# A change to a kernel

A Trainium2 kernel in raw Bass. Each change is traced through the code before it is run; then its result is given, and at the end why.

## The inputs

From the reference program:

~~~python
D_MODEL = 1024
BATCH = 1
SEQ = 256
DEPTH = 2
GRID_W = 64
CTX_LEN = 256
N_HEADS = 8
Q_LORA = 256
KV_LORA = 128
QK_NOPE = 64
QK_ROPE = 32
V_HEAD = 64
ATT_WIDTH = N_HEADS * V_HEAD
ATT_SCALE = (QK_NOPE + QK_ROPE) ** -0.5
ROPE_BASE = 10000.0
Q_BLOCK = 128
FOURIER_WIDTH = 256
POOL_WINDOWS = (2, 4, 8, 16)
POOL_GROUP = 64
POOL_WIDTH = POOL_GROUP * len(POOL_WINDOWS)
N_BRANCH = 3
IN_WIDTH = Q_LORA + KV_LORA + QK_ROPE + FOURIER_WIDTH + POOL_WIDTH + N_BRANCH * D_MODEL
SPLITS = (Q_LORA, Q_LORA + KV_LORA, Q_LORA + KV_LORA + QK_ROPE,
          Q_LORA + KV_LORA + QK_ROPE + FOURIER_WIDTH,
          Q_LORA + KV_LORA + QK_ROPE + FOURIER_WIDTH + POOL_WIDTH)
PEER_HEADS = 8
N_KEYS = 128
N_EXPERTS = N_KEYS * N_KEYS
PEER_QDIM = 256
PEER_TOPK = 16
TOKEN_BLOCK = 128
EPS = 1e-6
DEPTH_2 = 1
HEAD_DIM = 64
ATT_WIDTH_2 = D_MODEL // 2
RWKV_WIDTH = D_MODEL - ATT_WIDTH_2
ATT_HEADS = ATT_WIDTH_2 // HEAD_DIM
RWKV_HEADS = RWKV_WIDTH // HEAD_DIM
AAA_LORA = 64
def setup_inputs(seed=0):
    out = dict(first_inputs(seed))
    for name, value in second_inputs(seed + 1).items():
        if name != "x":
            out[name + "_2"] = value
    return out
def setup_inputs(seed=0):
    import zlib
    import numpy as np
    out = dict(_drawn_inputs(seed))
    spreads = {}
    factors = {'ctx': 3.729,
     'b_mod': 3.685,
     'norm1_g': 5.989,
     'norm2_g': 4.273,
     'b_gate': 8.0,
     'q_norm_g': 8.0,
     'kv_norm_g': 8.0,
     'pool_scale': 7.913,
     'final_g': 2.793,
     'norm1_g_2': 4.937,
     'q_norm_g_2': 8.0,
     'k_norm_g_2': 8.0,
     'w_decay_up_2': 7.856,
     'k_k_2': 5.664,
     'k_a_2': 4.375,
     'lnx_g_2': 8.0,
     'lnx_b_2': 33.274,
     'norm2_g_2': 8.0,
     'peer_w_query_2': 3.573,
     'peer_sub_keys1_2': 3.729,
     'peer_sub_keys2_2': 3.695,
     'peer_u_2': 4.027,
     'peer_v_2': 3.595}
    for name, (base, spread) in spreads.items():
        noise = np.random.default_rng([zlib.crc32(name.encode()), seed]).standard_normal(out[name].shape)
        drawn = base * np.exp(spread * noise) if base else spread * noise
        out[name] = __import__('jax').numpy.asarray(drawn.astype(out[name].dtype))
    for name, factor in factors.items():
        out[name] = (out[name] * factor).astype(out[name].dtype)
    return out
~~~

## The kernel

This version passes the check below. Parts that the changes do not touch are left out, as marked.

~~~python
import math
import numpy as np
import concourse.bass as bass
import concourse.mybir as mybir
from contextlib import ExitStack
F32 = mybir.dt.float32
U32 = mybir.dt.uint32
I32 = mybir.dt.int32
ALU = mybir.AluOpType
ACT = mybir.ActivationFunctionType
AX = mybir.AxisListType.X
M, AD, SU = ALU.mult, ALU.add, ALU.subtract
# ... lines 13 to 60 left out
    return {k: np.ascontiguousarray(v.reshape(128, -1), dtype=np.float32) for k, v in c.items()}
GROUP0 = ("zeros", "ident", "iota")
GROUP1 = ("cos", "sin", "pool", "rcos", "rsin")
GROUP2 = ("dist", "lcnt", "tri", "msk", "sel", "selT", "hblk")
# ... lines 65 to 71 stand in the diff
GK = 16
LAG = GK + 2
NEXT = 128
class Ring:
# ... lines 76 to 82 left out
        self.i, self.n, self.at, self.ap = i, n, at, ap
class Mem:
    def __init__(self, arena, *ranges):
        self.arena, self.free = arena, [list(r) for r in ranges]
# ... lines 87 to 102 left out
class Walk:
    def __init__(self, e, K):
        self.e, self.K, self.S = e, K, K.S
        self.got, self.put, self.known, self.latest, self.before = {}, {}, {}, None, None
        self.uses = [0] * 8
        self.rings = {k: Ring(v) for k, v in RINGS.items()}
        self.ring = self.rings["wide"]
        self.slots = {k: Ring(v) for k, v in SLOTS.items()}
        self.slot = self.slots["three"]
# ... lines 112 to 117 stand in the diff
            self.known[sem.name] = value
    def next(self, sem, n=1):
        self.got[sem.name] = self.got.get(sem.name, 0) + n
        return sem, self.got[sem.name]
    def inc(self, sem, n=1):
        self.put[sem.name] = self.put.get(sem.name, 0) + n
        self.before, self.latest = self.latest, (sem, self.put[sem.name])
        return sem, n
    def own(self):
        return self.latest
    def follow(self, inc):
        at = self.before if inc else self.latest
        if at:
            self.wait_ge(*at)
    def mark(self, name):
        self.K.marks[name] = self.latest
    def bank(self, ring=None):
        ring = ring or self.ring
        i = ring.ids[ring.turn % len(ring.ids)]
        ring.turn += 1
        self.uses[i] += 1
        return Bank(i, self.uses[i], self.K.psum[:, 512 * i:512 * i + 512])
    def vacant(self, b):
        return self.S.free[b.i], b.n - 1
    def full(self, b):
        return self.S.full[b.i], b.n
    def drained(self, b):
        return self.S.free[b.i], b.n
    def fill(self, b):
        self.before, self.latest = self.latest, (self.S.full[b.i], b.n)
        return self.S.full[b.i], 1
    def drain(self, b):
        self.before, self.latest = self.latest, (self.S.free[b.i], b.n)
        return self.S.free[b.i], 1
    def load(self, parts=1):
# ... lines 153 to 161 left out
    def weave(self, front, back, rate, rings=("front", "back"), slots=(None, None), done=()):
        ring, slot = self.ring, self.slot
# ... lines 164 to 192 left out
        self.ring, self.slot = ring, slot
    def run(self, stage):
        for _ in stage:
            self.units += 1
    def X(self, t):
        return self.K.XR[:, t, :] if t < 2 else self.K.CR[:, t - 2, :]
    def fence(self):
        self.next(self.S.fence_vector)
        self.next(self.S.fence_scalar)
    def settled(self):
        for sem in (self.S.fence_vector, self.S.fence_scalar):
            self.wait_ge(sem, self.got.get(sem.name, 0) or self.put.get(sem.name, 0))
# ... lines 205 to 214 left out
    def units_of(self, n):
        for _ in range(n):
            yield
    def begin(self):
# ... lines 219 to 224 stand in the diff
        yield from self.units_of(2 * len(HTs))
    def small_weights(self, l):
        pass
    def small_done(self):
        pass
    def qkv(self, l, t, z, m, QT=None, KT=None, VV=None):
        yield from self.units_of(3 * ((QT is not None) + (KT is not None)))
    def attend(self, nk, bufs, QT, kvs, AT):
        yield from self.units_of(82)
# ... lines 234 to 237 left out
    def gate_first(self, l, MX, ga, ty, AT):
        yield from self.units_of(8)
    def project(self, l, who, MX, ty):
        yield from self.units_of(4)
# ... lines 242 to 288 left out
    def prep(self, bf, d, chunks):
# ... lines 290 to 298 left out
    def main(self):
        K, A, NB = self.K, self.K.A, self.K.NB
        GR, BG, BCR, GR2 = K.GR, K.BG, K.BCR, K.GR2
        area = lambda *ranges: Mem(K.arena, *ranges)
        zrow = lambda t: K.H2[:, t, 0:928]
        zpair = lambda who: K.H2[:, 2 * who:2 * who + 2, 0:928]
        tables, gelu, gelu2 = (A["peer_down"], A["peer_up"]), ACT.Gelu_apprx_tanh, ACT.Gelu
        def temps(mem):
            return dict(qt=mem(768), kt=mem(768), kvt=mem(1024), junk=mem(256), rt=mem(3, 128), CQ=mem(2, 128), CK=mem(128))
# ... lines 308 to 312 left out
        def att_bufs(mem):
            return [mem(512) for _ in range(2)], [mem(512) for _ in range(2)], mem(512)
        m0 = area((BG, NB))
        HTc, KTc, VVc = m0(8, 256), m0(8, 256), m0(2, 512)
        after_c = BG + 5120
        QT, AFP = m0(8, 256), m0(8, 256)
        AT, FT, PL = AFP[:, 0:4, :], AFP[:, 4:6, :], AFP[:, 6:8, :]
        T0 = BG + 9216
        mx = area((GR2, BG))
        HTx, KTx, VVx = mx(8, 256), mx(8, 256), mx(2, 512)
        def mix_rest(l, who, HT, HP):
            self.small_weights(l)
            yield from self.spread(l, PL, FT, zpair(who), QT.rearrange("p (f c) n -> p f c n", c=2)[:, 0:2, :, :], QT[0:64, 4:8, :])
            self.fence()
            mem = area((T0, NB))
            yield from self.gates(l, {0: AT, 1: FT, 2: PL}, QT, [mem(256) for _ in range(3)], mem(256), HT)
            self.fence()
            yield from self.project(l, who, QT, area((T0, NB))(512))
            self.fence()
            yield from self.modulate(l, A["norm2_g"][l], 3, who, HP)
            self.fence()
        def start1():
# ... lines 335 to 341 left out
            tm = temps(area((T0, NB)))
# ... lines 343 to 349 left out
        QA, pt, HTp = pm(16, 256), peer_top(pm), pm(8, 256)
        def ctx_mix(queries):
# ... lines 352 to 354 left out
            tm = temps(area((T0, NB)))
# ... lines 356 to 358 left out
            self.small_done()
            self.fence()
            yield from self.attend(2, att_bufs(area((T0, NB))), QT, [(KTc, VVc)], AT)
            self.fence()
            yield from mix_rest(0, 1, HTc, HTc)
            yield from self.peer_q(0, 2, pt, HTc, QA)
            yield from self.peer_topk(0, 3, pt, QA)
            self.fence()
# ... lines 367 to 373 stand in the diff
            yield from self.modulate(1, A["norm1_g"][1], 0, 0, HTc)
            self.fence()
            for c0, n in ((0, 512), (512, 416)):
                yield from self.tok_major(1, c0, n, lambda i: K.H2[:, i, c0:c0 + n], (HTc,))
            self.fence()
            self.small_weights(1)
            tm = temps(area((T0, NB)))
            for t in (0, 1):
                yield from self.qkv(1, t, zrow(t), tm, QT, KTc, VVc)
            self.fence()
            yield from self.spread(1, PL, FT, zpair(0), MX.rearrange("p (f c) n -> p f c n", c=2)[:, 0:2, :, :], MX[0:64, 4:8, :])
            self.fence()
            mem = area((L1E, NB))
            yield from self.gates(1, {1: FT, 2: PL}, MX, [mem(256) for _ in range(3)] + [ga], mem(256), HTc)
        def ctx_then_x(queries):
            yield from ctx_mix(queries)
# ... lines 390 to 397 stand in the diff
        self.weave(self.gather([0, 1, 2, 3], tables, gelu, [(0, 0, 5), (0, 0, 5), (0, 1, 5), (0, 1, 5)]),
                   ctx_then_x(queries), RATE0, done=done)
        self.folded(4)
# ... lines 401 to 421 stand in the diff
        self.run(self.modulate(1, A["norm2_g"][1], 3, 0, HTc))
        self.fence()
        self.slot, self.ring = self.slots["two"], self.rings["back"]
        self.keys_there()
        queries = self.peer_q(1, 0, pt, HTc, QA)
        done = self.until(queries, (0, 0))
        blocks = (3, 4, 5, 6, 0, 1, 2)
        def queries_then_second(queries):
            yield from queries
# ... lines 431 to 438 stand in the diff
            self.second_vectors()
            yield from self.second_norm(0)
            for j in blocks:
                yield from self.z_block(0, j)
        self.second_consts()
        self.weave(self.gather([0, 1], tables, gelu, [(1, 0, 5), (1, 0, 5)]), queries_then_second(queries), RATE1, done=done)
        self.folded(6)
        self.fence()
        self.slot, self.ring = self.slots["three"], self.rings["wide"]
# ... lines 448 to 462 left out
        self.weave(recur_and_first(), self.attend2(), 2.0, rings=("step", "attend"))
# ... lines 464 to 466 left out
            self.weave(self.steps(bt % 2, bt), preps(bt + 1) if bt < 3 else iter(()), 2.25, rings=("step", "prep"))
# ... lines 468 to 476 left out
        self.slot, self.ring = self.slots["two"], self.rings["back"]
# ... lines 478 to 505 left out
class Vector(Walk):
    def tt(self, o, a, b, op, inc=None, free=False):
        if not free:
            self.follow(inc)
        self.e.tensor_tensor(o, a, b, op).then_inc(*(inc or self.inc(self.S.vec)))
    def ts(self, o, a, s1, s2, op0, op1, inc=None, free=False):
        if not free:
            self.follow(inc)
        if s2 is None:
            self.e.tensor_scalar(o, a, s1, None, op0).then_inc(*(inc or self.inc(self.S.vec)))
        else:
            self.e.tensor_scalar(o, a, s1, s2, op0, op1).then_inc(*(inc or self.inc(self.S.vec)))
    def stt(self, o, a, s, b, op0, op1, inc=None, free=False, accum=None):
        if not free:
            self.follow(inc)
        self.e.scalar_tensor_tensor(o, a, s, b, op0, op1, accum_out=accum).then_inc(*(inc or self.inc(self.S.vec)))
    def copy(self, o, a, inc=None):
        self.follow(inc)
        self.e.tensor_copy(o, a).then_inc(*(inc or self.inc(self.S.vec)))
    def red(self, o, a, op, inc=None):
        self.follow(inc)
        self.e.tensor_reduce(o, a, AX, op).then_inc(*(inc or self.inc(self.S.vec)))
    def recip(self, o, a, inc=None):
        self.follow(inc)
        self.e.reciprocal(o, a).then_inc(*(inc or self.inc(self.S.vec)))
    def memset(self, o, v, inc=None):
        self.follow(inc)
        self.e.memset(o, v).then_inc(*(inc or self.inc(self.S.vec)))
    def fence(self):
        self.e.memset(self.K.token_v, 0.0).then_inc(*self.inc(self.S.fence_vector))
        self.wait_ge(*self.next(self.S.fence_scalar))
# ... lines 537 to 542 stand in the diff
        self.wait_ge(*self.next(S.x_in, 16 * 7))
    def modvec(self, l, at, js):
        K, S = self.K, self.S
        m = 2 if l < 2 else 1
        for j in js:
            bias, md = K.arena[0:m, at + 512 * (j % 2):at + 512 * (j % 2) + 512], K.arena[0:m, at + 1024 + 512 * (j % 2):at + 1536 + 512 * (j % 2)]
            b = self.bank()
            self.wait_ge(*self.full(b))
            self.wait_ge(*self.next(S.bias_in[j % 2], 16))
            stored = self.got.get(S.mod_out[j % 2].name, 0)
            if stored:
                self.wait_ge(S.mod_out[j % 2], stored)
            self.got[S.mod_out[j % 2].name] = stored + 16
# ... lines 556 to 561 stand in the diff
        self.ts(o, o, 1.0 / w, 1e-6, M, AD, inc=self.inc(S.norm_mean))
        self.wait_ge(*self.next(S.norm_root))
        self.recip(o, o)
    def modulate(self, l, g, i0, who, HT):
        K, S = self.K, self.S
# ... lines 567 to 581 left out
    def tok_major(self, l, c0, n, dst, HTs):
        self.load()
        for i in range(2 * len(HTs)):
            b = self.bank()
            if i % 2 == 0:
                self.wait_ge(*self.full(b))
                self.copy(dst(i), b.ap[:, 0:n], inc=self.drain(b))
            yield
    def small_weights(self, l):
        self.sq = self.load(3)
    def rope(self, v, nh, t, m, turned=None):
        K = self.K
# ... lines 594 to 602 left out
        self.tt(x2, r[2], r[0], AD, inc=turned and self.inc(turned))
    def qkv(self, l, t, z, m, QT=None, KT=None, VV=None):
        K, S = self.K, self.S
        n = t % 2
        parts = ([(0, 256)] if QT is not None else []) + ([(256, 128)] if KT is not None else [])
        for c0, w in parts:
# ... lines 609 to 613 left out
        if QT is not None:
            qt = m["qt"]
            for j in range(2):
                b = self.bank()
                self.wait_ge(*self.full(b))
                self.copy(qt[:, 384 * j:384 * j + 384], b.ap[:, 0:384], inc=self.drain(b))
# ... lines 620 to 626 left out
        if KT is not None:
            kvt, kt = m["kvt"], m["kt"]
            for j in range(2):
                b = self.bank()
                self.wait_ge(*self.full(b))
                self.copy(kvt[:, 512 * j:512 * j + 512], b.ap, inc=self.drain(b))
# ... lines 633 to 644 left out
    def attend(self, nk, bufs, QT, kvs, AT):
        K, S = self.K, self.S
        rs, nm, mx = K.small[:, 16:24], K.small[:, 24:32], K.small[:, 32:40]
        PB, PT, at = bufs
# ... lines 649 to 679 left out
        K = self.K
# ... lines 681 to 717 left out
    def gate_first(self, l, MX, ga, ty, AT):
        self.load()
        for j in range(8):
            b = self.bank()
            self.wait_ge(*self.full(b))
            self.tt(ty, ga[:, j, :], b.ap[:, 0:256], M, inc=self.drain(b))
            self.tt(MX[:, j, :], MX[:, j, :], ty, AD)
            yield
    def project(self, l, who, MX, ty):
        n0, g, g_in = self.row()
        self.wait_ge(*g_in)
        for c in range(2):
            self.load()
            for i in range(2):
                b = self.bank()
                self.wait_ge(*self.full(b))
                self.tt(ty, b.ap, g[:, 512 * c:512 * c + 512], M, inc=self.drain(b))
                xs = self.X(2 * who + i)[:, 512 * c:512 * c + 512]
                self.tt(xs, xs, ty, AD)
                yield
        self.mark(("row", n0))
# ... lines 739 to 747 left out
    def peer_first(self, t, m, blk):
        S = self.S
# ... lines 750 to 754 left out
        src = [b.ap[:, 128 * j:128 * j + 128] for j in range(4)]
        yield from self.top16(v, ix, src, [m["tmp"][:, j, :] for j in range(4)], b)
    def top16(self, v, ix, src, tmp, b=None):
        e, S, n = self.e, self.S, len(v)
        self.wait_ge(*self.own())
        step = [None] * n
# ... lines 761 to 785 left out
        K, S = self.K, self.S
# ... lines 787 to 828 left out
        K, S = self.K, self.S
# ... lines 830 to 873 left out
        K, S = self.K, self.S
# ... lines 875 to 885 left out
        K, S = self.K, self.S
# ... lines 887 to 900 left out
        K, S = self.K, self.S
        x, h, rs = K.XR[:, t, :], K.H2[:, t, :], K.small[:, t:t + 1]
        self.norm_scale(rs, D)
        self.stt(x, x, rs, K.final_g, M, M, inc=self.inc(S.final_x))
# ... lines 905 to 907 left out
        self.tt(h, h, self.sh, AD, inc=self.inc(S.modulated))
# ... lines 909 to 922 left out
        K = self.K
# ... lines 924 to 937 left out
        K, S = self.K, self.S
        ss, mx, nm, rs = K.small[:, 0:8], K.small[:, 8:16], K.small[:, 16:24], K.small[:, 24:32]
        rows = K.rows2
# ... lines 941 to 986 left out
    def recur(self):
        K, S = self.K, self.S
        rows, s8, s8b = K.rows2, K.small[:, 40:48], K.small[:, 48:56]
# ... lines 990 to 1039 left out
    def prep(self, bf, d, chunks):
        K, S = self.K, self.S
# ... lines 1042 to 1052 left out
        self.tt(Q, K.ident.unsqueeze(1).to_broadcast([128, 4, 128]), Mt, SU, inc=self.inc(S.inverse0))
# ... lines 1054 to 1065 left out
        for i in range(3):
            b = self.bank()
            self.wait_ge(*self.full(b))
            self.tt(Q, Q, units4(b.ap), AD, inc=self.drain(b))
# ... lines 1070 to 1073 left out
        for ci in range(2):
            b = self.bank()
            self.wait_ge(*self.full(b))
            self.tt(q["ve"][:, 2 * ci:2 * ci + 2, :].rearrange("p g (h v) -> p g h v", h=4), groups(b.ap), K.hb4, M, inc=self.drain(b))
        yield
        b = self.bank()
        self.wait_ge(*self.full(b))
        self.tt(Q, Q, units4(b.ap), SU, inc=self.drain(b))
# ... lines 1082 to 1085 left out
        self.memset(self.K.ST, 0.0, inc=self.inc(self.S.state))
        yield
    def steps(self, bf, bt):
        K, S = self.K, self.S
        for ci in range(2):
            for d in range(2):
                b = self.bank()
                self.wait_ge(*self.full(b))
                self.tt(K.UE[d], groups(b.ap), K.hbn4, M, inc=self.drain(b))
                yield
            for d in range(2):
                pr, c = slice(64 * d, 64 * d + 64), chunks_of(bt, d)[ci]
                b2, b3 = self.bank(), self.bank()
                self.wait_ge(*self.full(b2))
                self.tt(K.ST[pr, :], K.ST[pr, :], b2.ap[pr, :], AD, inc=self.drain(b2))
                pc = K.PI[pr, c, :, 31 if d == 0 else 0]
                self.tt(heads(K.ST[pr, :]), heads(K.ST[pr, :]), pc.unsqueeze(2).to_broadcast([64, 8, 64]), M, inc=self.inc(S.state))
                self.wait_ge(*self.full(b3))
                self.tt(K.YE[d], groups(b3.ap), K.hb4, M, inc=self.drain(b3))
                yield
    def close(self):
        K, S = self.K, self.S
        s8, rows = K.small[:, 40:48], K.rows2
# ... lines 1109 to 1127 left out
class Tensor(Walk):
    zs = {}
    def mm(self, o, l, r, start, stop):
        return self.e.matmul(o, l, r, start=start, stop=stop)
    def turn4(self, b, src, fill=True):
        n = len(src)
        for i, (o, x) in enumerate(src):
            ins = self.e.transpose(o, x, self.K.ident)
            if i == n - 1 and fill:
                ins.then_inc(*self.fill(b))
    def fence(self):
        self.wait_ge(*self.next(self.S.fence_vector))
        self.wait_ge(*self.next(self.S.fence_scalar))
# ... lines 1141 to 1143 left out
    def modvec(self, l, at, js):
        K = self.K
        m, c0 = (2, 0) if l < 2 else (1, 2)
        for j in js:
            s = self.load()
            w = s.ap.rearrange("p (k n) -> p k n", n=512)
            b = self.bank()
            self.wait_ge(*s.at)
            self.wait_ge(*self.vacant(b))
            for k in range(8):
# ... lines 1154 to 1159 stand in the diff
        self.row(), self.row(), self.row()
        for n, t in enumerate((2 * who, 2 * who + 1)):
            self.wait_ge(*self.next(S.modulated))
            for j in range(2):
                b = self.bank()
                self.wait_ge(*self.vacant(b))
                self.turn4(b, [(b.ap[:, 128 * i:128 * i + 128], K.H2[:, t, 512 * j + 128 * i:512 * j + 128 * i + 128]) for i in range(4)])
                self.hT = b
                yield
    def block(self, s, n):
        return s.ap[:, 0:8 * n].rearrange("p (k n) -> p k n", n=n)
    def tok_major(self, l, c0, n, dst, HTs):
        s = self.load()
        w = self.block(s, n)
        self.wait_ge(*s.at)
        for i in range(2 * len(HTs)):
            HT = HTs[i // 2]
            b = self.bank()
            self.wait_ge(*self.vacant(b))
            for k in range(8):
                ins = self.mm(b.ap[:, 0:n], HT[:, k, 128 * (i % 2):128 * (i % 2) + 128], w[:, k, 0:n], k == 0, k == 7)
            ins.then_inc(*self.fill(b))
            if i == 2 * len(HTs) - 1:
                self.mark(("w", s.i, s.n))
            yield
    def small_weights(self, l):
        self.sq = s = self.load(3)
        s.uq = s.ap[:, 0:1536].rearrange("p (k n) -> p k n", n=768)
        s.ukv = s.ap[:, 1536:2560]
        s.grp = s.ap[0:64, 2560:2816].rearrange("p (g d) -> p g d", g=4)
        self.wait_ge(*s.at)
    def small_done(self):
        self.mark(("w", self.sq.i, self.sq.n))
    def qkv(self, l, t, z, m, QT=None, KT=None, VV=None):
        S, sq, n = self.S, self.sq, t % 2
        parts = ([(0, 2)] if QT is not None else []) + ([(256, 1)] if KT is not None else [])
        for c0, nk in parts:
# ... lines 1197 to 1203 left out
        if QT is not None:
            self.wait_ge(*self.drained(bq))
            for j in range(2):
# ... lines 1207 to 1210 left out
                i.then_inc(*self.fill(bj))
# ... lines 1212 to 1215 left out
            else:
                self.wait_ge(*self.drained(bj))
# ... lines 1218 to 1222 left out
        if KT is not None:
            self.wait_ge(*self.drained(b))
            for j in range(2):
                bj = self.bank()
                self.wait_ge(*self.vacant(bj))
                self.mm(bj.ap, m["CK"], sq.ukv[:, 512 * j:512 * j + 512], True, True).then_inc(*self.fill(bj))
# ... lines 1229 to 1236 left out
    def attend(self, nk, bufs, QT, kvs, AT):
        PB, PT, at = bufs
# ... lines 1239 to 1249 left out
        def values(t, h, bs, ab):
# ... lines 1251 to 1257 left out
            for i in range(nk):
                VV = kvs[i // 2][1]
# ... lines 1260 to 1278 left out
        K, sq = self.K, self.sq
# ... lines 1280 to 1344 left out
    def gate_first(self, l, MX, ga, ty, AT):
        s = self.load()
        w = s.ap.rearrange("p (k n) -> p k n", n=1024)
        self.wait_ge(*s.at)
        for j in range(8):
            b = self.bank()
            self.wait_ge(*self.vacant(b))
            for k in range(4):
                i = self.mm(b.ap[:, 0:256], w[:, k, 128 * j:128 * j + 128], AT[:, k, :], k == 0, k == 3)
            i.then_inc(*self.fill(b))
            if j == 7:
                self.mark(("w", s.i, s.n))
            yield
    def project(self, l, who, MX, ty):
        self.row()
        for c in range(2):
            s = self.load()
            w = self.block(s, 512)
            self.wait_ge(*s.at)
            for i in range(2):
                b = self.bank()
                self.wait_ge(*self.vacant(b))
                for k in range(8):
                    ins = self.mm(b.ap, MX[:, k, 128 * i:128 * i + 128], w[:, k, :], k == 0, k == 7)
                ins.then_inc(*self.fill(b))
                if i == 1:
                    self.mark(("w", s.i, s.n))
                yield
    def peer_q(self, l, t, m, HT, QA):
        S = self.S
# ... lines 1375 to 1392 left out
        K = self.K
# ... lines 1394 to 1417 left out
        K, S = self.K, self.S
# ... lines 1419 to 1444 left out
        K, S = self.K, self.S
# ... lines 1446 to 1455 left out
        K = self.K
# ... lines 1457 to 1472 left out
        K = self.K
# ... lines 1474 to 1490 left out
        K, S = self.K, self.S
# ... lines 1492 to 1531 left out
        K, S = self.K, self.S
# ... lines 1533 to 1573 left out
    def prep(self, bf, d, chunks):
        K, S = self.K, self.S
# ... lines 1576 to 1586 left out
        def prod(l, r, rows=slice(0, 128)):
# ... lines 1588 to 1640 left out
        prod(K.AR, Q, rows=pr)
# ... lines 1642 to 1647 left out
    def steps(self, bf, bt):
        K, S = self.K, self.S
        self.wait_ge(*self.drained(self.last_prep))
        for ci in range(2):
            made = []
            for d in range(2):
# ... lines 1654 to 1657 left out
                for g in range(2):
                    n, cs = 2 * ci + g, slice(256 * g, 256 * g + 256)
                    self.mm(b.ap[:, cs], K.TA[bf][pr, n, :], K.ST[pr, cs], True, False)
                    i = self.mm(b.ap[:, cs], q["tl"][:, n, :], q["ve"][:, n, :], False, True)
                i.then_inc(*self.fill(b))
                made.append(b)
                yield
            for d in range(2):
# ... lines 1666 to 1668 left out
                self.wait_ge(*self.drained(made[d]))
                ug = [K.UE[d][:, g, :, :].rearrange("p h v -> p (h v)") for g in range(2)]
                for g in range(2):
                    n, cs = 2 * ci + g, slice(256 * g, 256 * g + 256)
# ... lines 1673 to 1675 left out
                i.then_inc(*self.fill(b3))
                self.wait_ge(*self.vacant(b2))
                for g in range(2):
                    n, cs = 2 * ci + g, slice(256 * g, 256 * g + 256)
                    self.mm(b2.ap[pr, cs], q["br"][:, n, :], ug[g], True, False)
                    i = self.mm(b2.ap[pr, cs], q["kr"][:, n, :], q["ve"][:, n, :], False, True)
                i.then_inc(*self.fill(b2))
                self.wait_ge(*self.drained(b3))
# ... lines 1684 to 1691 left out
        K, S = self.K, self.S
# ... lines 1693 to 1699 left out
class Scalar(Walk):
    def act(self, o, i, f, inc=None, scale=1.0, bias=0.0, accum=None, free=False):
        if not free:
            self.follow(inc)
        self.e.activation(o, i, f, bias=bias, scale=scale, accum_out=accum).then_inc(*(inc or self.inc(self.S.act)))
    def evict(self, b, o, i, scale=1.0):
        self.wait_ge(*self.full(b))
        self.act(o, i, ACT.Copy, scale=scale, inc=self.drain(b))
    def fence(self):
        K, S = self.K, self.S
        self.act(K.token_s, K.token_s2, ACT.Copy, inc=self.inc(S.fence_scalar))
        self.wait_ge(*self.next(S.fence_vector))
    def take_row(self, src, stored=False):
        n, buf, there = self.row()
        if n >= 4:
            self.wait_ge(*self.K.marks["row", n - 4])
        if stored:
            for i in range(2):
                self.wait_ge(self.S.mod_out[i], self.put[self.S.mod_out[i].name])
        latest = self.latest
        self.e.dma_start(buf, src.partition_broadcast(128)).then_inc(*self.inc(self.S.row[n % 4], 16))
        self.latest = latest
# ... lines 1722 to 1724 left out
    def begin(self):
        K, S = self.K, self.S
# ... lines 1727 to 1734 left out
        self.act(K.svb, K.cv, ACT.Sigmoid, inc=self.inc(S.silu_sig))
        self.wait_ge(*self.next(S.x_in, 16 * 7))
    def modvec(self, l, at, js):
        K, S = self.K, self.S
        m = 2 if l < 2 else 1
# ... lines 1740 to 1745 stand in the diff
            self.latest = latest
            yield
    def norm_scale(self, x, o, junk):
        S = self.S
        self.act(junk, x, ACT.Square, accum=o, inc=self.inc(S.norm_squares))
        self.wait_ge(*self.next(S.norm_mean))
        self.act(o, o, ACT.Sqrt, inc=self.inc(S.norm_root))
    def modulate(self, l, g, i0, who, HT):
        K, S = self.K, self.S
        self.take_row(g)
        self.take_mod(l, who, i0 + 1)
        self.take_mod(l, who, i0)
        for n, t in enumerate((2 * who, 2 * who + 1)):
            self.norm_scale(self.X(t), K.small[:, t:t + 1], K.H2[:, t, :])
            for j in range(2):
                b = self.bank()
                self.evict(b, HT[:, 4 * j:4 * j + 4, 128 * n:128 * n + 128], b.ap.rearrange("p (i n) -> p i n", n=128))
                yield
    def tok_major(self, l, c0, n, dst, HTs):
        self.load()
        for i in range(2 * len(HTs)):
            b = self.bank()
            if i % 2 == 1:
                self.evict(b, dst(i), b.ap[:, 0:n])
            yield
    def small_weights(self, l):
        self.sq = self.load(3)
    def qkv(self, l, t, z, m, QT=None, KT=None, VV=None):
        K, n = self.K, t % 2
        parts = ([(0, 256, 24, 2)] if QT is not None else []) + ([(256, 128, 26, 1)] if KT is not None else [])
        for c0, w, col, nk in parts:
            self.norm_scale(z[:, c0:c0 + w], K.small[:, 8:9], m["junk"][:, 0:w])
            b = self.bank()
            self.wait_ge(*self.full(b))
            for k in range(nk):
                o = m["CQ"][:, k, :] if nk == 2 else m["CK"]
                self.act(o, b.ap[:, 128 * k:128 * k + 128], ACT.Copy, scale=K.cols2[:, l, col + k:col + k + 1],
                         inc=self.drain(b) if k == nk - 1 else None)
# ... lines 1784 to 1795 left out
    def attend(self, nk, bufs, QT, kvs, AT):
        K, S = self.K, self.S
        rs, nm = K.small[:, 16:24], K.small[:, 24:32]
        PB, PT, at = bufs
        inner, out = Ring(self.ring.ids[:-1]), Ring(self.ring.ids[-1:])
        def scores(t, h):
# ... lines 1802 to 1805 left out
            self.act(PB[h % 2][:, 0:128 * nk], b.ap[:, 0:128 * nk], ACT.Exp, scale=ATT_SCALE, bias=nm[:, h:h + 1],
                     accum=rs[:, h:h + 1], inc=self.drain(b))
# ... lines 1808 to 1841 left out
        K = self.K
# ... lines 1843 to 1857 left out
    def gate_first(self, l, MX, ga, ty, AT):
        self.load()
        for j in range(8):
            self.bank()
            yield
    def project(self, l, who, MX, ty):
        self.take_mod(l, who, 2)
        for c in range(2):
            self.load()
            for i in range(2):
                self.bank()
                yield
# ... lines 1870 to 1884 left out
        K, S = self.K, self.S
# ... lines 1886 to 1889 left out
        self.act(gt, gt, ACT.Exp, inc=self.inc(S.gate_exp))
# ... lines 1891 to 1896 left out
        K, S = self.K, self.S
# ... lines 1898 to 1926 left out
    def second_vectors(self):
        K, S = self.K, self.S
# ... lines 1929 to 1931 left out
        latest = self.latest
        self.e.dma_start(K.final_g, K.A["final_g"].partition_broadcast(128)).then_inc(*self.inc(S.final_in, 16))
        self.latest = latest
    def second_norm(self, t):
        K, S = self.K, self.S
# ... lines 1937 to 1958 left out
        K, S = self.K, self.S
# ... lines 1960 to 1991 left out
    def recur(self):
        K, S = self.K, self.S
        s8 = K.small[:, 40:48]
        for t in range(2):
# ... lines 1996 to 2005 left out
            for d in range(2):
                yield
                b = self.bank()
                self.wait_ge(*self.drained(b))
                self.act(K.E_[d], K.E_[d], ACT.Sigmoid, inc=self.inc(S.decayed))
                b = self.bank()
                self.wait_ge(*self.drained(b))
# ... lines 2013 to 2018 left out
            for hf in range(2):
                b = self.bank()
                self.wait_ge(*self.full(b))
                if hf:
                    self.wait_ge(*self.drained(used))
                self.act(at4(K.PI, t, hf), v4(b.ap), ACT.Exp, scale=-CE)
                self.act(K.T1, b.ap, ACT.Exp, scale=CE, inc=self.drain(b))
                yield
                b = self.bank()
                self.wait_ge(*self.full(b))
                self.act(K.T2, b.ap, ACT.Exp, scale=-CE, inc=self.drain(b))
# ... lines 2030 to 2033 left out
    def prep(self, bf, d, chunks):
        K = self.K
# ... lines 2036 to 2081 left out
    def close(self):
        K, S = self.K, self.S
        s8 = K.small[:, 40:48]
        for t in range(2):
            self.wait_ge(*self.next(S.var_mean))
            self.act(s8, s8, ACT.Sqrt, inc=self.inc(S.var_root))
            for j in range(2):
                b = self.bank()
# ... lines 2090 to 2095 stand in the diff
        down, up = tables
        for s in range(total + LAG):
            n, k = divmod(s, NEXT)
            yield (tiles[n], k // 32) if s < total and k % 32 == 0 else None
# ... lines 2100 to 2120 left out
class Sync(Walk):
    def fetch(self, s, f, src):
        if s.n > 1:
            self.wait_ge(*self.K.marks["w", s.i, s.n - 1])
        if s.i == 2 and self.base:
            self.wait_ge(self.S.down, self.base)
        self.e.dma_start(f(s.ap), src).then_inc(self.S.w[s.i], 16)
# ... lines 2128 to 2130 left out
        K, S = self.K, self.S
        self.e.dma_start(K.K0, K.A["k0"]).then_inc(S.const_in, 16)
        self.e.dma_start(K.cv, K.A["cvec"].rearrange("p (k n) -> p k n", n=3)).then_inc(S.const_in, 16)
    def modvec(self, l, at, js):
        K, A, S = self.K, self.K.A, self.S
        m = 2 if l < 2 else 1
        src = A["w_mod"][l] if l < 2 else A["ada_w_2"][0]
        biases = A["b_mod"][l:l + 1, :] if l < 2 else A["ada_b_2"][0:1, :]
        if l:
            self.settled()
        for j in js:
            cs = slice(512 * j, 512 * j + 512)
            if j > 1:
                self.wait_ge(*K.marks["bias", l, j - 2])
            self.e.dma_start(K.arena[0:m, at + 512 * (j % 2):at + 512 * (j % 2) + 512],
                             biases[0, cs].partition_broadcast(m)).then_inc(S.bias_in[j % 2], 16)
            self.fetch(self.load(), lambda a: a.rearrange("p (k n) -> p k n", n=512), src[:, cs].rearrange("(p k) n -> p k n", k=8))
            yield
    def tok_major(self, l, c0, n, dst, HTs):
        self.block(self.K.A["w_in"][l], c0, n)
        yield from self.units_of(2 * len(HTs))
    def small_weights(self, l):
        A = self.K.A
        s = self.load(3)
        self.fetch(s, lambda a: a[:, 0:1536].rearrange("p (k n) -> p k n", n=768), A["w_uq"][l].rearrange("(k p) n -> p k n", p=128))
        self.fetch(s, lambda a: a[:, 1536:2560], A["w_ukv"][l])
        self.fetch(s, lambda a: a[0:64, 2560:2816].rearrange("p (g d) -> p g d", g=4), A["w_grp"][l].rearrange("g c d -> c g d"))
    def gates(self, l, srcs, MX, gs, ty, HT):
        A = self.K.A
        for j in range(8):
            s = self.load(3 + len(srcs))
            for i in range(3):
                c0 = 928 + 1024 * i + 128 * j
# ... lines 2164 to 2172 left out
    def gate_first(self, l, MX, ga, ty, AT):
        self.fetch(self.load(), lambda a: a.rearrange("p (k n) -> p k n", n=1024), self.K.A["w_oa"][l].rearrange("(k p) n -> p k n", p=128))
        yield from self.units_of(8)
    def project(self, l, who, MX, ty):
        if l == 2:
            self.settled()
        for c in range(2):
            self.block(self.K.A["w_out"][l] if l < 2 else self.K.A["w_out_2"][0], 512 * c, 512)
            yield from self.units_of(2)
# ... lines 2182 to 2186 left out
    def second_consts(self):
        K, A, S = self.K, self.K.A, self.S
# ... lines 2189 to 2193 left out
    def second_mu(self):
        K, A, S = self.K, self.K.A, self.S
# ... lines 2196 to 2198 left out
        for name, o in K.rows2.items():
            src = A[name][0]
            if name == "r_k_2":
                src = src.rearrange("h n -> (h n)")
            elif o.shape[1] == 1024:
                src = src.rearrange("a n -> (a n)")
# ... lines 2205 to 2209 left out
    def second_rows(self):
        K, A, S = self.K, self.K.A, self.S
# ... lines 2212 to 2217 left out
        K, S = self.K, self.S
# ... lines 2219 to 2229 left out
def memory(nc, ctx, K):
    K.NB = NB = 53200
    K.arena = arena = ctx.enter_context(nc.sbuf_tensor("arena", [128, NB], F32))
    K.psum = ctx.enter_context(nc.psum_tensor("ps", [128, 4096], F32))
    K.modd = nc.dram_tensor("mod_scratch", (5, 6144), F32, kind="Internal").ap()
    keep = Mem(arena, (0, NB))
    here = lambda: keep.free[0][0]
    K.XR, K.CR = keep(2, D), keep(2, D)
    K.K0 = keep(160)
    K.ident, K.iota = K.K0[:, 16:144], K.K0[:, 144:160]
    K.before, K.after = K.K0[:, 15:143], K.K0[:, 17:145]
    K.small = keep(64)
    K.token_v, K.token_s, K.token_s2 = (K.small[0:1, 60 + i:61 + i] for i in range(3))
    K.token_s2 = K.small[:, 62:63]
    K.token_s = K.small[:, 61:62]
    K.cv, K.svb, K.cols2 = keep(8, 3), keep(8, 3), keep(2, 29)
    K.KE = keep(2048)
# ... lines 2247 to 2249 left out
    K.wbuf = [keep(4096) for _ in range(2)]
    K.BCR = BCR = here()
    K.rowbuf = [keep(D) for _ in range(4)]
    K.H2R = H2R = here()
    K.H2 = keep(4, D)
    K.EI, K.GT = keep(4, 128, dt=I32), keep(4, 128)
    K.GR = GR = here()
    K.BG, K.GR2 = GR + 9728, GR + 4096
    K.wbuf.append(arena[:, GR:GR + 4096])
    gm = Mem(arena, (GR, K.BG))
    K.ds, K.us = [gm(D) for _ in range(ND)], [gm(D) for _ in range(NU)]
    K.dg, K.AA, K.AW = [gm(128) for _ in range(4)], [gm(128) for _ in range(2)], [gm(128) for _ in range(2)]
    K.tpb = gm(512)
    K.HP, K.ap, K.av = K.psum[:, 0:1024], K.psum[:, 1024:1536], K.psum[:, 1536:2048]
    K.routed_at = [(0, 32, 64), (0,), (0, 32, 64), (0,)]
# ... lines 2265 to 2270 left out
    K.KC, c = consts(GROUP1)
    K.kcos, K.ksin = (c[k].rearrange("p (k n) -> p k n", n=256) for k in ("cos", "sin"))
    K.kpool = c["pool"].rearrange("p (g k n) -> p g k n", g=4, k=2)
    K.krc, K.krs = (c[k].rearrange("p (t a e) -> p t a e", t=2, a=2) for k in ("rcos", "rsin"))
    K.K2, c = consts(GROUP2)
    K.dist, K.lcnt = (c[k].rearrange("p (k n) -> p k n", n=256) for k in ("dist", "lcnt"))
    K.tri, K.msk, K.sel, K.selT = (c[k].rearrange("p (k n) -> p k n", n=128) for k in ("tri", "msk", "sel", "selT"))
    K.hb4, K.hbn4 = (c["hblk"][:, i:i + 4].unsqueeze(1).unsqueeze(3).to_broadcast([128, 2, 4, 64]) for i in (0, 4))
    K.HT2 = Mem(arena, (2048, 4096))(8, 256)
    zb, rb = K.BG, K.BG + 6656
    K.Z2 = Mem(arena, (zb, rb))(2, 3328)
    rows = Mem(arena, (rb, NB))
    K.rows2 = {}
    for name, n in (("lnx_g_2", 512), ("lnx_b_2", 512), ("k_k_2", 512), ("k_a_2", 512), ("r_k_2", 512),
                    ("w_decay0_2", 1024), ("a_gate0_2", 1024), ("q_norm_g_2", 64), ("k_norm_g_2", 64)):
        K.rows2[name] = rows(n)
    mb = rows.free[0][0]
    K.MU = rows(2, 1792)
    K.STAY = K.KE[:, 256:2048]
    K.final_g, K.edges = K.H2[:, 2, :], K.H2[:, 3, 0:256]
    K.MIX = K.H2[:, 2:4, :]
    bcm = Mem(arena, (BCR, H2R))
    K.LW, K.QN, K.KN, K.BI = bcm(5, 512), bcm(512), bcm(512), bcm(2, 256)
    wr = [arena[:, WR + 2048 * i:WR + 2048 * i + 2048] for i in range(4)] + [arena[:, GR + 2048 * i:GR + 2048 * i + 2048] for i in range(2)]
    K.AL, K.BE, K.KA, K.RO, K.PI = (w.rearrange("p (c h s) -> p c h s", c=8, h=8) for w in wr[:5])
# ... lines 2296 to 2316 left out
def semaphores(nc, ctx):
    S = Sems()
    one = lambda name: ctx.enter_context(nc.semaphore(name))
    several = lambda name, n: [one(f"{name}{i}") for i in range(n)]
# ... lines 2321 to 2326 stand in the diff
    S.modulated, S.latent, S.q_turned, S.k_ready = one("modulated"), one("latent"), one("q_turned"), one("k_ready")
    S.row_max, S.gate_shift, S.gate_exp, S.routed = one("row_max"), one("gate_shift"), one("gate_exp"), one("routed")
    S.row_in_psum, S.down, S.activated, S.weighted = one("row_in_psum"), one("down"), one("activated"), one("weighted")
    S.down_in, S.up_in = several("down_in", ND), several("up_in", NU)
    S.diagonal, S.up_vector, S.up_tensor = one("diagonal"), one("up_vector"), one("up_tensor")
    S.sum_read, S.tile_done, S.keys_in = one("sum_read"), one("tile_done"), one("keys_in")
    S.full, S.free = several("full", 8), several("free", 8)
# ... lines 2334 to 2384 left out
def build(nc, arrays, debug=None):
    A = {k: nc.dram_tensor("in_" + k, a.shape, mybir.dt.from_np(a.dtype), kind="ExternalInput").ap()
# ... lines 2387 to 2400 left out
~~~

## The check

Each version is built for the chip and then run in the instruction-level simulator with its race detector on. The run must end, and the outputs must be finite and agree with the reference within bounds. A version can fail by a data race, a semaphore race, a deadlock, NaN or inf, wrong values, a read of memory that it has not written, or a refusal by the build. The simulator fills memory that was never written with NaN and refuses most reads of bytes that still belong to an earlier tile.

## Change 1, to the kernel above

~~~diff
--- before.py
+++ after.py
@@ -65,7 +65,8 @@
 WIDTH = {"zeros": 16, "ident": 128, "iota": 16, "cos": 512, "sin": 512, "pool": 2048, "rcos": 32, "rsin": 32,
          "dist": 512, "lcnt": 512, "tri": 512, "msk": 1024, "sel": 512, "selT": 512, "hblk": 8}
 RINGS = {"wide": [0, 1, 2, 3, 4, 5, 6, 7], "front": [0, 1, 2, 3], "back": [4, 5, 6, 7],
-         "attend": [3, 4, 5, 6], "prep": [3, 4, 5], "step": [0, 1, 2]}
+         "attend": [3, 4, 5, 6], "prep": [3, 4, 5], "step": [0, 1, 2],
+         "most": [0, 1, 2, 3, 4, 5], "few": [6, 7]}
 SLOTS = {"three": [0, 1, 2], "two": [0, 1], "third": [2]}
 BRANCH = (("w_oa", 4), ("w_ob", 2), ("w_oc", 2))
 ND = NU = 4
@@ -112,6 +113,7 @@
         self.wuse, self.wfull = [0] * 3, [0] * 3
         self.rows, self.units = 0, 0
         self.base, self.shared = 0, 0
+        self.sums, self.parts = 0, 0
     def wait_ge(self, sem, value):
         if value > self.known.get(sem.name, 0):
             self.e.wait_ge(sem, value)
@@ -219,6 +221,8 @@
         pass
     def modvec(self, l, at, js):
         yield from self.units_of(len(js))
+    def modsum(self, l, bias, at, js):
+        yield from self.units_of(len(js) * (2 * (2 if l < 2 else 1) + 2))
     def modulate(self, l, g, i0, who, HT):
         yield from self.units_of(4)
     def tok_major(self, l, c0, n, dst, HTs):
@@ -367,7 +371,6 @@
         MX, ga = K.arena[:, T0:T0 + 2048].rearrange("p (k n) -> p k n", n=256), K.arena[:, T0 + 2048:T0 + 4096].rearrange("p (k n) -> p k n", n=256)
         L1E = T0 + 4096
         def x_mix():
-            yield from self.modvec(1, T0, range(12))
             yield ("after", 2 * NEXT + LAG + 2)
             self.folded(2)
             self.fence()
@@ -390,8 +393,14 @@
             yield from x_mix()
         self.begin()
         self.run(self.modvec(0, NB - 2048, range(4)))
-        self.weave(start1(), self.modvec(0, NB - 2048, range(4, 12)), 0.13, slots=("two", "third"))
-        self.run(mix_rest(0, 0, HTx, HTp))
+        def x_first():
+            yield from start1()
+            yield from mix_rest(0, 0, HTx, HTp)
+        def vectors():
+            yield from self.modvec(0, NB - 2048, range(4, 12))
+            yield ("after", 36)
+            yield from self.modsum(1, K.arena[:, BG - 512:BG], T0 + 2560, range(12))
+        self.weave(x_first(), vectors(), lambda s: 0.25 if s < 36 else 0.5, rings=("most", "few"), slots=("two", "third"))
         self.slot, self.ring = self.slots["two"], self.rings["back"]
         queries = self.peer_q(0, 0, pt, HTp, QA)
         done = self.until(queries, (0, 0))
@@ -401,21 +410,23 @@
         self.fence()
         self.slot, self.ring = self.slots["three"], self.rings["wide"]
         self.keys_in()
-        self.run(self.modulate(1, A["norm1_g"][1], 0, 1, HTx))
-        self.fence()
-        self.run(self.tok_major(1, 256, 160, lambda i: K.H2[:, 2 + i, 256:416], (HTx,)))
-        self.fence()
-        self.small_weights(1)
-        tm = temps(area((BG, BG + 2048), (L1E, NB)))
-        for t in (2, 3):
-            self.run(self.qkv(1, t, zrow(t), tm, None, KTx, VVx))
-        self.small_done()
-        self.fence()
-        self.run(self.attend(4, att_bufs(area((BG, BG + 2048), (L1E, NB))), QT, [(KTc, VVc), (KTx, VVx)], AT))
-        self.fence()
-        self.run(self.gate_first(1, MX, ga, area((L1E, NB))(256), AT))
-        self.fence()
-        self.run(self.project(1, 0, MX, area((L1E, NB))(512)))
+        def x_second():
+            yield from self.modulate(1, A["norm1_g"][1], 0, 1, HTx)
+            self.fence()
+            yield from self.tok_major(1, 256, 160, lambda i: K.H2[:, 2 + i, 256:416], (HTx,))
+            self.fence()
+            self.small_weights(1)
+            tm = temps(area((BG, BG + 2048), (L1E, NB)))
+            for t in (2, 3):
+                yield from self.qkv(1, t, zrow(t), tm, None, KTx, VVx)
+            self.small_done()
+            self.fence()
+            yield from self.attend(4, att_bufs(area((BG, BG + 2048), (L1E, NB))), QT, [(KTc, VVc), (KTx, VVx)], AT)
+            self.fence()
+            yield from self.gate_first(1, MX, ga, area((L1E, NB))(256), AT)
+            self.fence()
+            yield from self.project(1, 0, MX, area((L1E, NB))(512))
+        self.weave(x_second(), self.modsum(2, K.H2[:, 0, 0:512], K.H2R + 512, range(12)), 0.55, rings=("most", "few"), slots=("two", "third"))
         self.fence()
         pm = area((BG + 2048, NB))
         QA, pt = pm(16, 256), peer_top(pm)
@@ -431,8 +442,6 @@
             yield from self.peer_topk(1, 1, pt, QA)
             self.fence()
             self.second_keys()
-            yield from self.modvec(2, K.H2R + 2048, range(12))
-            self.fence()
             self.second_mu()
             yield ("after", NEXT + LAG + 2)
             self.folded(5)
@@ -537,6 +546,8 @@
     def begin(self):
         K, S = self.K, self.S
         self.e.memset(K.token_v, 0.0).then_inc(*self.inc(S.vec))
+        self.memset(K.small[:, 56:59], 0.0)
+        self.memset(K.small[:, 57:58], 1.0)
         self.wait_ge(*self.next(S.const_in, 32))
         self.wait_ge(*self.next(S.silu_sig))
         self.tt(K.svb, K.svb, K.cv, M, inc=self.inc(S.silu))
@@ -556,6 +567,42 @@
             self.tt(md, b.ap[0:m, :], bias, AD, inc=self.drain(b))
             self.mark(("bias", l, j))
             yield
+    def modsum(self, l, bias, at, js):
+        K, S = self.K, self.S
+        m, c0 = (2, 0) if l < 2 else (1, 2)
+        acc = [K.arena[:, at + 512 * a:at + 512 * a + 512] for a in range(m)]
+        md = K.arena[0:m, at + 512 * m:at + 512 * m + 512]
+        for j in js:
+            for half in range(2):
+                self.parts += 1
+                self.wait_ge(S.sums_in[half], 16 * ((self.parts + 1) // 2))
+                w = K.wbuf[2][:, 2048 * half:2048 * half + 2048].rearrange("p (k n) -> p k n", n=512)
+                for k in range(4):
+                    for a in range(m):
+                        col = K.svb[:, 4 * half + k, c0 + a:c0 + a + 1]
+                        end = k == 3 and a == m - 1
+                        inc = self.inc(S.acc_made) if end and half else None
+                        if half == 0 and k == 0:
+                            self.ts(acc[a], w[:, k, :], col, None, M, None)
+                        else:
+                            self.stt(acc[a], w[:, k, :], col, acc[a], M, AD, inc=inc)
+                    if k == 3:
+                        self.mark(("sums", self.parts))
+                    if k == 3 or (m == 2 and k == 1):
+                        yield
+            b = self.bank()
+            yield
+            self.wait_ge(*self.full(b))
+            self.wait_ge(*self.next(S.sum_bias, 16))
+            for i in range(2):
+                self.wait_ge(S.mod_out[i], self.got.get(S.mod_out[i].name, 0))
+            self.got[S.mod_out[j % 2].name] += 16
+            self.tt(md, b.ap[0:m, :], bias[0:m, :], AD, inc=self.drain(b))
+            self.sums += 1
+            self.mark(("sum bias", self.sums))
+            yield
+        for i in range(2):
+            self.wait_ge(S.mod_out[i], self.got[S.mod_out[i].name])
     def norm_scale(self, o, w):
         S = self.S
         self.wait_ge(*self.next(S.norm_squares))
@@ -1154,6 +1201,20 @@
                 i = self.mm(b.ap[0:m, :], K.svb[:, k, c0:c0 + m], w[:, k, :], k == 0, k == 7)
             i.then_inc(*self.fill(b))
             self.mark(("w", s.i, s.n))
+            self.mark("third slot")
+            yield
+    def modsum(self, l, bias, at, js):
+        K, S = self.K, self.S
+        m = 2 if l < 2 else 1
+        for j in js:
+            yield from self.units_of(2 * m)
+            b = self.bank()
+            self.wait_ge(*self.vacant(b))
+            self.wait_ge(*self.next(S.acc_made))
+            for a in range(m):
+                i = self.mm(b.ap[0:m, :], K.small[:, 57 - a:57 - a + m], K.arena[:, at + 512 * a:at + 512 * a + 512], a == 0, a == m - 1)
+            i.then_inc(*self.fill(b))
+            yield
             yield
     def modulate(self, l, g, i0, who, HT):
         K, S = self.K, self.S
@@ -1740,6 +1801,19 @@
         for j in js:
             md = K.arena[0:m, at + 1024 + 512 * (j % 2):at + 1536 + 512 * (j % 2)]
             b = self.bank()
+            self.wait_ge(*self.drained(b))
+            latest = self.latest
+            self.e.dma_start(K.modd[2 * l:2 * l + m, 512 * j:512 * j + 512], md).then_inc(*self.inc(S.mod_out[j % 2], 16))
+            self.latest = latest
+            yield
+    def modsum(self, l, bias, at, js):
+        K, S = self.K, self.S
+        m = 2 if l < 2 else 1
+        md = K.arena[0:m, at + 512 * m:at + 512 * m + 512]
+        for j in js:
+            yield from self.units_of(2 * m)
+            b = self.bank()
+            yield
             self.wait_ge(*self.drained(b))
             latest = self.latest
             self.e.dma_start(K.modd[2 * l:2 * l + m, 512 * j:512 * j + 512], md).then_inc(*self.inc(S.mod_out[j % 2], 16))
@@ -2090,6 +2164,29 @@
                 self.evict(b, K.HT2[:, 4 * j:4 * j + 4, 128 * t:128 * t + 128], b.ap.rearrange("p (i n) -> p i n", n=128))
             yield
 class Pool(Walk):
+    def modsum(self, l, bias, at, js):
+        K, A, S = self.K, self.K.A, self.S
+        m = 2 if l < 2 else 1
+        src = A["w_mod"][l] if l < 2 else A["ada_w_2"][0]
+        biases = A["b_mod"][l:l + 1, :] if l < 2 else A["ada_b_2"][0:1, :]
+        if l == 1:
+            self.wait_ge(*K.marks["third slot"])
+        else:
+            self.settled()
+        for j in js:
+            cs = slice(512 * j, 512 * j + 512)
+            rows = src[:, cs].rearrange("(p k) n -> p k n", k=8)
+            for half in range(2):
+                self.parts += 1
+                if self.parts > 2:
+                    self.wait_ge(*K.marks["sums", self.parts - 2])
+                self.e.dma_start(K.wbuf[2][:, 2048 * half:2048 * half + 2048].rearrange("p (k n) -> p k n", n=512),
+                                 rows[:, 4 * half:4 * half + 4, :]).then_inc(S.sums_in[half], 16)
+            if self.sums:
+                self.wait_ge(*K.marks["sum bias", self.sums])
+            self.sums += 1
+            self.e.dma_start(bias[0:m, :], biases[0, cs].partition_broadcast(m)).then_inc(S.sum_bias, 16)
+            yield from self.units_of(2 * m + 2)
     def gather(self, tiles, tables, gelu, rows):
         K, S = self.K, self.S
         base, total = self.base, NEXT * len(tiles)
@@ -2321,6 +2418,7 @@
     S.vec, S.act = one("vec"), one("act")
     S.fence_vector, S.fence_scalar = one("fence_vector"), one("fence_scalar")
     S.const_in, S.silu_sig, S.silu, S.x_in = one("const_in"), one("silu_sig"), one("silu"), one("x_in")
+    S.sums_in, S.sum_bias, S.acc_made = several("sums_in", 2), one("sum_bias"), one("acc_made")
     S.bias_in, S.mod_out = several("bias_in", 2), several("mod_out", 2)
     S.norm_squares, S.norm_mean, S.norm_root = one("norm_squares"), one("norm_mean"), one("norm_root")
     S.row, S.w = several("row", 4), several("w", 3)
~~~

### Trace

1. Hunks in order.
- `RINGS` gains "most" (banks 0-5) and "few" (banks 6, 7).
- `Walk` gains counters `sums`, `parts` and a default `modsum` of `len(js)*(2m+2)` units, m=2 for l<2, else 1.
- `x_mix` loses `modvec(1, T0, ...)`.
- `mix_rest(0,0,...)` now runs inside a weave as `x_first`, against `vectors`: `modvec(0)` j=4..11, `("after", 36)`, then `modsum(1)` with bias at `BG - 512` and sums at `T0 + 2560`.
- Layer-1 x work becomes `x_second`, woven with `modsum(2)` in `H2[:, 0:2]`.
- `modvec(2)` and the fence after it go.
- Vector: `small[:, 56:59]` is filled and `modsum` added. Tensor: mark "third slot", `modsum`. Scalar: `modsum`. Pool: `modsum` loading `wbuf[2]`.
- New semaphores: `sums_in` (2), `sum_bias`, `acc_made`.

2. Unit counts, since a weave pairs the engines by yields. Vector with m=2 yields at k=1 and k=3 in each half, 4 units; with m=1 only at k=3, 2 units. Then one after `self.bank()` and one at the end: 2m+2. Tensor: 2m, then two. Scalar: 2m, one after bank, one at the end. Pool: `units_of(2 * m + 2)`. All give 6 for l=1 and 4 for l=2. Every engine that uses a bank takes one per j, all in the back's ring "few", so use numbers agree.

3. Could the engines wait in a circle? Trip j: Pool issues both halves in unit 1; Vector's last `stt` increments `acc_made` in unit 2m; Tensor waits `acc_made` in unit 2m+1 and fills; Vector waits `full` and Scalar waits `drained` in unit 2m+2. Each wait points to an earlier unit or, within the first one, Pool to Vector and, within the last one, Vector to Scalar. Vector's `mod_out` wait in trip j names the store of j-1. No circle among these lines.

4. Load values. `sums_in[half]` must reach `16 * ((self.parts + 1) // 2)`: parts 1 and 2 give 16 and 16, parts 23 and 24 give 192, and in the second call part 25 gives 208 on half 0. Pool continues the same counter. Pool part 3 waits `marks["sums", 1]`, the `vec` value of the last `stt` of half 0; part 4 waits `marks["sums", 2]`, an `acc_made` value. So each half has only one DMA in flight per semaphore, which the Trainium skill's page on DMA demands, since two in flight can mix their increments. `sum_bias` is guarded likewise by `marks["sum bias", ...]`.

5. Does Vector overwrite `acc` while Tensor reads it? `ts` of trip j+1 follows `self.wait_ge(*self.full(b))` of trip j, attached to the last matmul. `md` is single: before `tt(md, ...)` Vector waits both `mod_out` semaphores at their `got`. After `modvec(0)` these are 96 each; after `modsum(1)` 192. The name exists before `+= 16`. Closed.

6. Arithmetic. `rows` uses "(p k) n -> p k n" with k=8, as `modvec` did, and column `4 * half + k` of `svb` matches. For m=2 the stationary for a=0 is columns 57, 58 = (1, 0), for a=1 columns 56, 57 = (0, 1); row a of PSUM becomes the partition sum of `acc[a]`. For m=1 column 57 alone. The start and stop flags open and close one group over the same output, so the second adds. `stt` takes SBUF operands from partition 0; the scalar is a [128, 1] operand. The final `tt` has one PSUM input. All legal.

7. Who writes `small[:, 56:59]`? `begin`, by two chained memsets; Tensor gets there through `acc_made`, later on Vector's chain. Printed users stop at 48:56 and resume at 60. Hidden lines could use 56-58, but nothing printed does.

8. `wbuf[2]` is GR..GR+4096. Pool waits "third slot", the fill after the last `modvec(0)` matmul (j=11, slot "third"). The fronts use slot "two", so no Sync fetch enters. HTx, KTx, VVx fill GR+4096..GR+9216, and bias takes GR+9216..GR+9728, the `tpb` bytes, idle until a gather. The gather needs routed work issued by Vector after its last use of these bytes. In the second call Pool calls `settled()` after the fence behind the first gather.

9. T0 region. `att_bufs` takes 5*512 = 2560 columns from T0, so the sums at T0+2560..T0+4096 begin exactly behind it. `temps` reaches T0+3584 (768+768+1024+256+384+256+128), hence overlaps; `("after", 36)` must put the first `ts` after the qkv units. If start1 has two modulates (8), two tok_major chunks of four (8), two full qkv (12) and two key-only ones (6), that is 34. Its lines are left out, so the 36 cannot be confirmed. Later, gates take 1024 and project 512 from T0, below 2560.

10. `HTp` is written at the end of `x_first`, perhaps while `modsum(1)` still runs: after unit 36 at rate 0.5, 72 units need 144 front units. `pm`'s start and `peer_top`'s size are left out, so whether HTp touches T0+2560..4096 is open.

11. Are modulation rows stored before being read? Rate 0.25 over 35 units gives 8.75, covering the 8 `modvec` units; the attention's 82 units come before `take_mod(l, who, 2)`. Scalar issues the stores itself and waits their `put` value. Layer 1's rows are read in `x_mix`, layer 2's after the second weave. Closed.

12. Second weave: bias H2[:,0,0:512], acc H2[:,0,512:1024], md H2[:,1,0:512]. The front uses H2[:, 2:4]. The next writer, `modulate(..., 3, 0, HTc)`, comes after a fence, and Vector reached that fence after its closing `mod_out` wait. Closed.

13. Removed waits: `Sync.modvec` called `settled()` for l=1 and l=2. In `x_mix` the next Sync work is `tok_major`, fetching into slots guarded by marks. Before `second_mu` the fence after `peer_topk` remains; whether `second_mu` itself calls `settled()` is left out. That the weave takes a callable rate is likewise not shown.

14. Weighing: semaphore values, operands, banks and lifetimes close on printed lines. The riskiest access is Vector's first write at T0+2560 beside `temps`, closed only by `("after", 36)` and an inferred count, then HTp. Either would be a data race, met first there. The forecast is a pass.

Verdict before the run: it passes the check (chance of passing: 70 in 100).

### Result

The version passed the check. It also gave the right result on a Trainium2 chip.

## Why change 1 passed

A near version failed with a data race:

~~~text
RaceCondition: Single-core race (core 0)
WRITE(arena) without proper synchronization with prior op READ(arena) that updates mod_out1 to 192, but this WRITE only waited on mod_out1 >= 176. The prior op is SDMA packets on HWDGE queue of Activation (qActDynamicHW) engines 0,1 (#40 on engine 0).
Prior Instruction I-19048 : ACT DMACopy wait:S[free7]>=10 out=[dt.float32@mod_scratch_set+17920:[[6144, 2], [1, 512]]] in=[dt.float32@arena_set+50514:[[53200, 2], [1, 512]]] queue=qActDynamicHW mode=Copy oob_is_err=True cce_op=AluOpType.bypass single_packet=False ant_dge_precooked=True  update:S[mod_out1]+=16
[cut]
~~~

From that version to this one:

~~~diff
--- before.py
+++ after.py
@@ -602,4 +602,6 @@
             self.mark(("sum bias", self.sums))
             yield
+        for i in range(2):
+            self.wait_ge(S.mod_out[i], self.got[S.mod_out[i].name])
     def norm_scale(self, o, w):
         S = self.S
~~~

The riskiest place is the end of the layer-1 `modsum`. Its `md` is a single buffer that Scalar's `dma_start` reads. Inside the loop each `tt(md, ...)` waits for the earlier stores, but nothing there waits for the last one. The closing loop over `self.wait_ge(S.mod_out[i], self.got[S.mod_out[i].name])` does: Vector's `got` is 96 per semaphore after `modvec(0)`, plus six stores each in `modsum(1)`, so 192. Later work ordered behind Vector then finds the bytes free.

The near version lacks exactly those two lines, and its message matches. The prior op stores to `mod_scratch` offset 17920 = 2*6144 + 11*512, so l=1, j=11. It raises `mod_out1` to 192, while the later write had waited only for 176, the value trip 11's `tt` asks for. `free7` at 10 fits bank 7: four uses in `modvec` j=4..11 and six in `modsum(1)`. The source offset 50514 is `md`, T0+3584, which puts T0 at 46930. The later write is not shown; it is likely a following phase reusing the T0 region.

The rule comes from the message and code: an engine that rewrites a buffer read by a DMA must be ordered after that DMA's completion, here by waiting for its completion count.

The trace in hindsight. Forecast right, but the deciding risk was only partly reached. Step 5 shows that `tt(md, ...)` is safe between trips and gets 96 and 192 right, but does not ask who rewrites `md` after layer 1's last store. Step 12 names the "closing `mod_out` wait" only for the second call.

Step 14 is false in "lifetimes close on printed lines": steps 9 and 10 left the T0+2560 and `HTp` lifetimes open, on left-out lines. It also ranks another access as riskiest; the near run raced on `md`.

Steps 7, 9, 10 and 13 rested on left-out lines or a guess, such as the 34 units. For this build the pass settles those doubts, the callable rate included. The recounted numbers of steps 2, 4, 8 and 9 hold.

To carry over. When a loop stores a shared scratch buffer by DMA and waits for each store only before the next overwrite, check that something also waits for the last store's full count before a later phase reuses those bytes.
